# A change to a kernel

A Trainium2 kernel in raw Bass. Each change is traced through the code before it is run; then its result is given, and at the end why.

## The inputs

From the reference program:

~~~python
D_MODEL = 1024
BATCH = 1
SEQ = 1024
DEPTH = 2
N_A = DEPTH // 2
N_B = DEPTH - N_A
RET_HEADS = 4
RET_QK_DIM = D_MODEL // RET_HEADS
RET_V_DIM = 2 * D_MODEL // RET_HEADS
RET_CHUNK = 128
ROPE_BASE = 10000.0
RET_IN_WIDTH = 2 * RET_HEADS * RET_QK_DIM + 2 * RET_HEADS * RET_V_DIM
FOX_HEADS = 16
FOX_HEAD_DIM = D_MODEL // FOX_HEADS
Q_BLOCK = 128
FORGET_BIAS_CENTER = 2.0
D_FF = 4 * D_MODEL
EPS = 1e-6
MAX_POS_OFFSET = 4096
kernel_name = "yoco_retention_forgetting_attention_adaln"
_drawn_inputs = setup_inputs
def setup_inputs(seed: int = 0) -> dict:
    key = jax.random.key(seed)
    ks = jax.random.split(key, 24)
    f32 = jnp.float32
    D = D_MODEL
    def w(k, shape, fan_in, s=1.0):
        return jax.random.normal(k, shape, f32) * (s * fan_in ** -0.5)
    def gain(k, shape):
        return 1.0 + 0.02 * jax.random.normal(k, shape, f32)
    x = jax.random.normal(ks[0], (BATCH, SEQ, D), f32)
    c = jax.random.normal(ks[1], (BATCH, D), f32)
    offset = jax.random.randint(ks[2], (BATCH, 1), 0, MAX_POS_OFFSET, dtype=jnp.int32)
    positions = offset + jnp.arange(SEQ, dtype=jnp.int32)[None, :]
    return {
        "x": x,
        "c": c,
        "positions": positions,
        "norm_mix_gain": gain(ks[3], (DEPTH, D)),
        "norm_mlp_gain": gain(ks[4], (DEPTH, D)),
        "w_ada": w(ks[5], (DEPTH, D, 6 * D), D, 0.5),
        "b_ada": 0.02 * jax.random.normal(ks[6], (DEPTH, 6 * D), f32),
        "w_mlp_in": w(ks[7], (DEPTH, D, D_FF), D),
        "w_mlp_out": w(ks[8], (DEPTH, D_FF, D), D_FF),
        "ret_w_in": w(ks[9], (N_A, D, RET_IN_WIDTH), D),
        "ret_norm_gain": gain(ks[10], (N_A, RET_HEADS, RET_V_DIM)),
        "ret_w_out": w(ks[11], (N_A, RET_HEADS * RET_V_DIM, D), RET_HEADS * RET_V_DIM),
        "kv_norm_gain": gain(ks[12], (D,)),
        "kv_w_ada": w(ks[13], (D, 2 * D), D, 0.5),
        "kv_b_ada": 0.02 * jax.random.normal(ks[14], (2 * D,), f32),
        "kv_w": w(ks[15], (D, 2 * D + FOX_HEADS), D),
        "forget_bias": FORGET_BIAS_CENTER + 0.1 * jax.random.normal(ks[16], (FOX_HEADS,), f32),
        "k_norm_gain": gain(ks[17], (FOX_HEAD_DIM,)),
        "fox_w_in": w(ks[18], (N_B, D, 2 * D), D),
        "q_norm_gain": gain(ks[19], (N_B, FOX_HEAD_DIM)),
        "fox_w_out": w(ks[20], (N_B, D, D), D),
    }
def setup_inputs(seed=0):
    import zlib
    import numpy as np
    out = dict(_drawn_inputs(seed))
    spreads = {}
    factors = {'norm_mix_gain': 7.494,
     'norm_mlp_gain': 4.746,
     'ret_norm_gain': 8.0,
     'kv_norm_gain': 31.413,
     'kv_b_ada': 8.0,
     'forget_bias': 8.0,
     'k_norm_gain': 32.922,
     'q_norm_gain': 32.906}
    for name, (base, spread) in spreads.items():
        noise = np.random.default_rng([zlib.crc32(name.encode()), seed]).standard_normal(out[name].shape)
        drawn = base * np.exp(spread * noise) if base else spread * noise
        out[name] = __import__('jax').numpy.asarray(drawn.astype(out[name].dtype))
    for name, factor in factors.items():
        out[name] = (out[name] * factor).astype(out[name].dtype)
    return out
~~~

## The kernel

This version passes the check below. Parts that the changes do not touch are left out, as marked.

~~~python
from contextlib import ExitStack
import numpy as np
import concourse.bass as bass
from concourse import mybir
ALU = mybir.AluOpType
ACT = mybir.ActivationFunctionType
AX = mybir.AxisListType
F32 = mybir.dt.float32
F32R = mybir.dt.float32r
BF16 = mybir.dt.bfloat16
I32 = mybir.dt.int32
P = 128
D = 1024
S = 1024
KT = D // P
HALF = 512
RET_HEADS = 4
RET_DK = D // RET_HEADS
RET_DV = 2 * D // RET_HEADS
VT = RET_DV // P
FOX_HEADS = 16
FOX_DH = D // FOX_HEADS
# ... lines 23 to 32 left out
A_FK, A_FF, A_FV, A_FQ, A_OG, A_MLP1, A_OUT = 104, 112, 113, 129, 137, 145, 177
# ... lines 34 to 41 left out
class Tally:
    def __init__(self, sem):
        self.sem, self.n, self.run = sem, 0, 0
    def add(self, ins):
# ... lines 46 to 57 left out
def build(nc, x, vec_a, vec_b, forget_bias, positions, w_ada, kv_w_ada, w_mlp_in, w_mlp_out, ret_w_in,
          ret_w_out, kv_w, fox_w_in, fox_w_out, ret_decay, out):
    with ExitStack() as ctx:
        def sem(name):
            return ctx.enter_context(nc.semaphore(name))
        def sb(name, shape, dt=F32):
            return ctx.enter_context(nc.sbuf_tensor(name, shape, dt))
        def region(nbytes, *layouts):
            base, sets = nc.sbuf_base, []
            for layout in layouts:
                with ExitStack() as scope:
                    sets.append([scope.enter_context(nc.sbuf_tensor(n, s, d)) for n, s, d in layout])
                    assert nc.sbuf_base - base <= nbytes + 64, (layout[0][0], nc.sbuf_base - base)
# ... lines 71 to 77 stand in the diff
            [("rq", [P, 2, S], F32), ("rk", [P, 2, S], F32), ("rv", [P, 8, RET_DV], F32),
# ... lines 79 to 105 stand in the diff
        ada = sb("ada", [P, 112])
        bias_a = sb("bias_a", [P, 112])
        vec = sb("vec", [P, 67])
        c_act = sb("c_act", [P, KT])
        mod = sb("mod", [P, 5, KT])
        gain_now = sb("gain_now", [P, VT])
        neg_max = sb("neg_max", [P, 8])
        max_split = sb("max_split", [P, 16])
        x_sums = sb("x_sums", [P, 8])
        f_bias = sb("f_bias", [FOX_HEADS, 1])
        chunk_decay = sb("chunk_decay", [P, 1])
# ... lines 117 to 119 left out
        relu_out = misc[:, 2:4, :]
# ... lines 121 to 131 left out
        qk_hi = misc[:, 3:5, :].bitcast(F32R)
# ... lines 133 to 139 left out
        ps = ctx.enter_context(nc.psum_tensor("ps", [P, 4, 2, HALF], F32))
        pair = [ps[:, b, :, :].rearrange("p a n -> p (a n)") for b in range(4)]
# ... lines 142 to 146 left out
        def half(hf):
            return slice(hf * HALF, (hf + 1) * HALF)
# ... lines 149 to 154 left out
        def h_temp(b, pos):
            if b in (0, 3):
                return stage[:, pos % 4, 0:HALF]
            return misc[:, 2 + pos % 4 // 2, half(pos % 2)]
        def scratch(name, shape):
            return nc.dram_tensor(name, shape, F32, kind="Internal").ap()
        qk_s = scratch("qk_s", (16, P, S))
        g_s = scratch("g_s", (16, P, S))
        v_s = scratch("v_s", (S, 2 * D))
        fk_hi_s, fk_lo_s = scratch("fk_hi_s", (8, P, S)), scratch("fk_lo_s", (8, P, S))
        fq_hi_s, fq_lo_s = scratch("fq_hi_s", (8, P, S)), scratch("fq_lo_s", (8, P, S))
# ... lines 166 to 172 stand in the diff
        ada_first_loaded = [sem(f"ada_first_loaded{i}") for i in range(4)]
        ada_loaded = [sem(f"ada_loaded{i}") for i in range(2)]
        hi_done, lo_done = sem("hi_done"), sem("lo_done")
        w_begun = sem("w_begun")
        a_full, a_free = sem("a_full"), sem("a_free")
        d_full, d_free = sem("d_full"), sem("d_free")
        sq_ready, sq_used, stat_full = sem("sq_ready"), sem("sq_used"), sem("stat_full")
        var_ready, rstd_done = sem("var_ready"), sem("rstd_done")
        xn_ready, h_hi_done, h_lo_done = sem("xn_ready"), sem("h_hi_done"), sem("h_lo_done")
        dve_step = sem("dve_step")
        vec_ps, vec_sb, c_done, mod_done = sem("vec_ps"), sem("vec_sb"), sem("c_done"), sem("mod_done")
        ada_acc_done, ada_ps_done, ada_read = sem("ada_acc_done"), sem("ada_ps_done"), sem("ada_read")
# ... lines 185 to 190 stand in the diff
        ret_loaded = [sem(f"ret_loaded{i}") for i in range(2)]
        ret_first_loaded, ret_second_loaded, ret_g_loaded = (
            sem("ret_first_loaded"), sem("ret_second_loaded"), sem("ret_g_loaded"))
        kt_full, kt_done, kv_full = sem("kt_full"), sem("kt_done"), sem("kv_full")
# ... lines 195 to 200 left out
        f_exp, f_abs, f_ln, f_cum, f_saved = sem("f_exp"), sem("f_abs"), sem("f_ln"), sem("f_cum"), sem("f_saved")
        f_hi_done, f_lo_done = sem("f_hi_done"), sem("f_lo_done")
        qk_hi_done, qk_lo_done = sem("qk_hi_done"), sem("qk_lo_done")
        qk_hi_saved = [sem(f"qk_hi_saved{i}") for i in range(2)]
        fox_qk_loaded = [sem(f"fox_qk_loaded{i}") for i in range(3)]
        fox_v_loaded = [sem(f"fox_v_loaded{i}") for i in range(2)]
        first_qk_loaded, first_v_loaded, first_ones_set, second_qk_loaded = (
            sem("first_qk_loaded"), sem("first_v_loaded"), sem("first_ones_set"), sem("second_qk_loaded"))
        og_loaded = sem("og_loaded")
        s_full, s_read, max_split_done, max_loaded = (
# ... lines 211 to 217 stand in the diff
        fox_blocks = [(hf, b, max(P * b, HALF * hf), HALF * (hf + 1) - max(P * b, HALF * hf))
                      for hf, order in ((0, (0, 1, 2, 3)), (1, (0, 1, 7, 2, 6, 3, 5, 4))) for b in order]
        NF = len(fox_blocks)
        HF0 = 4
        def fox_tiles(h):
            if h == 0:
                return q1_first[:], k1_first[:], q2_first[:], k2_first[:]
            return tuple(t[:, h % 3, :] for t in (q1, k1, q2, k2))
        def head_parts(h):
            def head(src):
                return src[h // 2, h % 2 * 64:h % 2 * 64 + 64, :]
            a1, b1, a2, b2 = (t.bitcast(F32) for t in fox_tiles(h))
            return ((a1[0:64], head(fq_lo_s)), (a1[64:128], head(fq_hi_s)), (b1[0:64], head(fk_hi_s)),
                    (b1[64:128], head(fk_lo_s)), (a2[64:68], gate_q_s[h]), (b2[64:70], gate_k_s[h]),
                    (a2[0:64], head(fq_hi_s)), (b2[0:64], head(fk_hi_s)))
        def score_pair(h, t):
            return pair[(h * 9 + t) % 2 + (2 if h == 0 else 0)]
# ... lines 235 to 252 left out
        T_SLOT = 4
# ... lines 254 to 256 left out
        def _(sp):
            sp.dma_start(rows_a, vec_a).then_inc(small_loaded, 16)
            sp.dma_start(rows_b, vec_b).then_inc(small_loaded, 16)
            sp.dma_start(f_bias[:], forget_bias).then_inc(small_loaded, 16)
            def load_pair(p, slot, src, first=False):
                if not first:
                    sp.wait_ge(lo_done, p - 1)
                dst = w_raw[:, slot, :].rearrange("p (k m) -> p k m", k=src.shape[1])
                sp.dma_start(dst, src).then_inc(w_loaded[slot], 16)
            def in_pair(w, col):
                return in_w(w)[:, :, bass.ds(col, 256)]
            def out_pair(w, row, j):
                rows = w[bass.ds(row, 512), :].rearrange("(k p) n -> p k n", p=P)
                return rows[:, :, j * 512:(j + 1) * 512]
            def half_pair(w, j, col):
                return w[j * 512:(j + 1) * 512, bass.ds(col, 512)].rearrange("(k p) n -> p k n", p=P)
            def ada_load(chunk, k, w, col):
                sp.wait_ge(ada_acc_done, chunk * 8 + (k - 1))
                sp.dma_start(ada_raw[:, k % 2, :], w[k * P:(k + 1) * P, bass.ds(col, 1024)])\
                  .then_inc(ada_loaded[k % 2], 16)
            sp.wait_ge(stage_dma[6], 16)
            for n in range(4):
                c, k = n // 2, n % 2 * 4
                sp.dma_start(ada_first[:, 4 * n:4 * n + 4, :],
                             in_w(w_ada[0])[:, k:k + 4, c * D:(c + 1) * D]).then_inc(ada_first_loaded[n], 16)
            load_pair(0, 0, in_pair(ret_w_in, 0), first=True)
            sp.wait_ge(angle_ready, 1)
            load_pair(1, 1, in_pair(ret_w_in, 256), first=True)
            sp.wait_ge(sq_ready, 8)
            def body(p, srcs, chunk, w_a, col_a):
                for j in range(2):
                    load_pair(p + (2 + j), j, srcs[j])
                    for k in range(4 * j, 4 * j + 4):
                        ada_load(chunk, k, w_a, col_a)
            with sp.Fori(0, 3) as i:
# ... lines 292 to 294 left out
            with sp.Fori(0, 3) as i:
# ... lines 296 to 311 left out
            sp.dma_start(wf_raw, in_w(kv_w)[:, :, 2 * D:2 * D + FOX_HEADS]).then_inc(wf_loaded, 16)
# ... lines 313 to 321 left out
            def save_max(h):
                sp.wait_ge(s_read, h * 9 + 9)
                for n in range(2):
                    row = fox_tiles(h)[2][68 + n:69 + n, :].bitcast(F32)
                    sp.dma_start(row, max_rows[8 * n:8 * n + 8, :]).then_inc(max_loaded, 16)
            for g in range(2):
                for j in range(2):
                    load_pair(g * 2 + (W_FOX + j), j, out_pair(fox_w_out, g * 512, j))
                for h in range(9) if g == 0 else range(9, FOX_HEADS):
                    save_max(h)
                    if h == 0:
                        sp.wait_ge(a_full, A_MLP1)
                        for dst, src in head_parts(1)[:4]:
                            sp.dma_start(dst, src).then_inc(second_qk_loaded, 16)
            mlp_loads(W_MLP1, 1)
            for t in range(8):
                if t in (5, 7):
                    sp.wait_ge(out_copied, t // 2 - 1)
                else:
                    sp.wait_ge(a_free, A_OUT + (t if t < 5 else 5) + 1)
                sp.dma_start(out[t * P:(t + 1) * P, :], out_stage[:, t, :]).then_inc(out_done, 16)
            sp.wait_ge(out_done, 16 * 8)
        @block.gpsimd
        def _(pool):
            nc.gpsimd.memset(ident[:], 0.0).then_inc(const_step, 1)
            nc.gpsimd.memset(ident_b[:], 0.0).then_inc(const_step, 1)
            nc.gpsimd.memset(mask_b[:], 0.0).then_inc(const_step, 1)
            pool.wait_ge(const_step, 3)
            for m in (ident, ident_b):
                nc.gpsimd.affine_select(out=m[:], in_=m[:], compare_op=ALU.not_equal, fill=1.0, base=0,
                                        pattern=[[-1, P]], channel_multiplier=1).then_inc(const_ready, 1)
            nc.gpsimd.affine_select(out=mask_b[:], in_=mask_b[:], compare_op=ALU.is_ge, fill=MASK, base=0,
                                    pattern=[[-1, P]], channel_multiplier=1).then_inc(const_ready, 1)
# ... lines 355 to 358 left out
            def wait_run(waited, value):
                pool.wait_ge(const_ready, 3)
                pool.wait_ge(waited, value)
            def spill(slot, dst, waited, value):
                wait_run(waited, value)
                pool.dma_start(dst, stage[:, slot, :]).then_inc(stage_dma[slot], 16)
            def spill_v(dst, unit, a_base, order):
                for n in range(4):
                    slot = T_SLOT + n % 2
                    wait_run(a_free, unit * 8 + (a_base + 2 * n + 2))
# ... lines 369 to 390 left out
            for j in range(2):
                pool.wait_ge(stage_dma[T_SLOT + j], T_FK)
            pool.wait_ge(rot_done, 8)
            def load_decay(h, in_tile, q_tile, done):
                dec = ret_decay[bass.ds(h, 1)]
                for dst, src in ((in_tile[:, 0:P], dec[:, :, 0:P].rearrange("a p n -> p (a n)")),
                                 (in_tile[:, P:388], dec[:, :, 0:260].rearrange("a p n -> p (a n)")),
                                 (q_tile, dec[:, 0:1, 0:260].rearrange("a b n -> (a b n)").partition_broadcast(P))):
                    pool.dma_start(dst, src).then_inc(done, 16)
            load_decay(0, rdec_first, qdec_first, ret_first_loaded)
            for dst, src in ((rk_first[:], qk_s[8:10, :, 0:HALF].rearrange("a p n -> p a n")),
                             (rq_first[:], qk_s[0:2, :, 0:HALF].rearrange("a p n -> p a n")),
                             (rv_first[:], v_s[0:HALF, 0:RET_DV].rearrange("(b p) n -> p b n", p=P))):
                pool.dma_start(dst, src).then_inc(ret_first_loaded, 16)
# ... lines 405 to 409 left out
            def load_head(h):
                def tokens(src, first, hf):
                    return src[bass.ds(first, 2), :, hf * HALF:(hf + 1) * HALF].rearrange("a p n -> p a n")
                for hf in range(2):
                    cols = slice(hf * HALF, (hf + 1) * HALF)
                    pool.dma_start(rq[:, :, cols], tokens(qk_s, h * 2, hf)).then_inc(ret_loaded[hf], 16)
                    pool.dma_start(rk[:, :, cols], tokens(qk_s, h * 2 + 8, hf)).then_inc(ret_loaded[hf], 16)
# ... lines 417 to 419 left out
                    pool.dma_start(rv[:, 4 * hf:4 * hf + 4, :], rows).then_inc(ret_loaded[hf], 16)
            def load_gate(h):
                pool.dma_start(rg[:], g_s[bass.ds(h * VT, VT)].rearrange("a p n -> p a n"))\
                    .then_inc(ret_g_loaded, 16)
            upper = slice(HALF, S)
            for dst, src in ((rq[:, :, upper], qk_s[0:2, :, upper].rearrange("a p n -> p a n")),
                             (rk[:, :, upper], qk_s[8:10, :, upper].rearrange("a p n -> p a n")),
                             (rv[:, 4:8, :], v_s[upper, 0:RET_DV].rearrange("(b p) n -> p b n", p=P))):
                pool.dma_start(dst, src).then_inc(ret_second_loaded, 16)
# ... lines 429 to 431 left out
            with pool.Fori(1, RET_HEADS) as h:
                wait_run(d_full, h * 16 - 15)
                load_head(h)
                wait_run(y_used, h * 8)
# ... lines 436 to 450 stand in the diff
            for dst, at, row in ((gate_k_s, 0, f_hi_row), (gate_k_s, 1, f_lo_row), (gate_k_s, 2, plus_row),
                                 (gate_k_s, 3, plus_row), (gate_k_s, 4, plus_row), (gate_k_s, 5, plus_row),
# ... lines 453 to 459 stand in the diff
            def load_v(h):
                at = h % 2 * 64
                rows = fv_s.rearrange("(b p) n -> p b n", p=P)[:, :, h * 64:h * 64 + 64]
                dst, done = (fv_first, first_v_loaded) if h == 0 else (fv[:, h % 2], fox_v_loaded[h % 2])
                pool.dma_start(dst[:, :, at:at + 64], rows).then_inc(done, 16)
            def load_og(pr):
                pool.dma_start(fog[:], og_s[pr]).then_inc(og_loaded, 16)
            for j in range(4):
                pool.wait_ge(stage_dma[j], E_OG)
            for j in range(2):
                pool.wait_ge(stage_dma[T_SLOT + j], T_FQ)
                pool.wait_ge(qk_hi_saved[j], 128)
            pool.wait_ge(f_saved, 160)
# ... lines 473 to 501 left out
        def _(act):
            def log_and_exp():
                nc.scalar.preload_act_table_set("natural_log_exp_and_others")
            def prep(p, slot, first=False):
# ... lines 506 to 508 left out
                nc.scalar.activation(w_hi[:, slot, :], w_raw[:, slot, :], ACT.Copy).then_inc(hi_done, 1)
# ... lines 510 to 515 left out
            def root(n, src, dst, scale):
                act.wait_ge(stat_full, n)
                nc.scalar.activation(dst, src, ACT.Ln, scale=scale, bias=EPS).then_inc(var_ready, 1)
                act.wait_ge(var_ready, n)
                nc.scalar.activation(dst, dst, ACT.Exp, scale=-0.5).then_inc(rstd_done, 1)
# ... lines 521 to 543 left out
            def evac(job, j, par, slot_free, func=ACT.Copy):
                act.wait_ge(a_full, job + (j + 1))
                act.wait_ge(stage_dma[j], slot_free)
                nc.scalar.activation(stage[:, j, :], pair[par], func).then_inc(a_free, 1)
# ... lines 548 to 555 left out
            for f in range(KT):
                act.wait_ge(a_full, f + 1)
                nc.scalar.activation(xT[:, f, :], pair[f % 2], ACT.Copy).then_inc(a_free, 1)
# ... lines 559 to 562 left out
            nc.scalar.activation(cosT[:], cosT[:], ACT.Sin, scale=-1.0, bias=float(np.pi / 2)).then_inc(trig_done, 1)
# ... lines 564 to 572 left out
            def v_trip(i, w_base, a_base, t_base, stage_free, order, after=None):
# ... lines 574 to 576 left out
                for n, t in enumerate(order):
                    slot = T_SLOT + n // 2 % 2
                    act.wait_ge(a_full, i * 8 + (a_base + n + 1))
                    act.wait_ge(stage_dma[slot], i * 32 + (t_base + 16 * (n // 4)))
                    nc.scalar.activation(stage[:, slot, half(n % 2)], bank[t], ACT.Copy).then_inc(a_free, 1)
# ... lines 582 to 588 left out
            def ret_head(h, first=False):
                decay = rdec_first if first else rdec
                def keys(c):
                    act.wait_ge(kt_full, h * 3 + c + 1)
                    for b in range(2):
                        part, at = slice(b * C, b * C + C), 384 - P * b
                        m = nc.scalar.activation(k_tok[:, c % 2, part], bank[KT_BANK[c]][:, part], ACT.Copy,
                                                 scale=decay[:, at:at + 1])
# ... lines 597 to 606 left out
                def root(hf):
# ... lines 608 to 612 left out
                    nc.scalar.activation(rstd_ret, rstd_ret, ACT.Exp, scale=-0.5).then_inc(yrstd_done, 1)
# ... lines 614 to 648 left out
            def mlp(w_base, a_base, ready_base):
                def slice_(s, fin=False):
                    for j in range(4):
                        if j % 2 == 0:
                            prep(s * 4 + (w_base + j // 2 + 1), (j // 2 + 1) % 2)
                        act.wait_ge(a_full, s * 4 + (a_base + j + 1))
                        act.wait_ge(z_ready, s * 4 + (ready_base + j - 1))
                        nc.scalar.activation(relu_out[:, j % 2, :], pair[(a_base + j) % 2], ACT.Relu)\
                          .then_inc(a_free, 1)
                        act.wait_ge(a_free, s * 4 + (a_base + j + 1))
                        nc.scalar.activation(z_hi[:, j, :], relu_out[:, j % 2, :], ACT.Square)\
# ... lines 660 to 663 left out
                with act.Fori(0, 7) as s:
                    slice_(s)
                slice_(7, fin=True)
            mlp(W_MLP0, A_MLP0, Z_MLP0)
            next_input(2, 2, D_FOX, W_FK)
            def head_norm_phase(trips, w_base, a_base, slot_base, u_base):
                def evac_head(i, j):
                    evac(i * 4 + a_base, j, (a_base + j) % 2, i * 16 + slot_base)
# ... lines 672 to 679 stand in the diff
                    nc.scalar.activation(t, pair[2 + j % 2], ACT.Ln, bias=EPS).then_inc(hvar_ready, 1)
                    act.wait_ge(hvar_ready, i * 4 + (u_base + j + 1))
                    nc.scalar.activation(t, t, ACT.Exp, scale=-0.5).then_inc(hrstd_done, 1)
                def head_high(i, j):
                    act.wait_ge(hn_done, i * 4 + (u_base + j + 3))
                    act.wait_ge(qk_lo_done, i * 4 + (u_base + max(j - 1, 0)))
                    act.wait_ge(qk_hi_saved[j % 2], i * 32 + (u_base * 8 + j // 2 * 16))
                    nc.scalar.activation(qk_hi[:, j % 2, :], stage[:, j, :], ACT.Copy).then_inc(qk_hi_done, 1)
                with act.Fori(0, trips) as i:
# ... lines 689 to 710 left out
            nc.scalar.activation(misc[0:FOX_HEADS, 0, :], pair[A_FF % 2][0:FOX_HEADS, :], ACT.Identity,
                                 bias=f_bias[:, 0:1]).then_inc(a_free, 1)
# ... lines 713 to 720 left out
            act.wait_ge(a_full, A_FQ)
# ... lines 722 to 730 left out
            nc.scalar.activation(f_hi_row.bitcast(F32R), misc[0:FOX_HEADS, 0, :], ACT.Copy).then_inc(f_hi_done, 1)
            for j in range(2):
                act.wait_ge(stage_dma[T_SLOT + j], T_FQ)
# ... lines 734 to 742 left out
            def inverse_sum(h, n):
# ... lines 744 to 750 left out
                nc.scalar.activation(log_sum[sums, n, :], log_sum[sums, n, :], ACT.Exp, scale=-1.0).then_inc(inv_done, 1)
            def z_high(pr, n):
                cols = slice(HALF * n, HALF * (n + 1))
                act.wait_ge(y_gated, pr * 4 + n + 3)
                nc.scalar.activation(z_hi[:, pr % 4, cols], y_fox[:, cols], ACT.Copy).then_inc(z_hi_done, 1)
# ... lines 756 to 774 left out
            for t in (0, 1, 2, 3, 4, 6):
                act.wait_ge(a_full, A_OUT + t + 1)
                nc.scalar.activation(out_stage[:, t, :], pair[(A_OUT + t) % 2], ACT.Copy).then_inc(a_free, 1)
        @block.vector
        def _(dve):
            step = Tally(dve_step)
            TT, TS, STT = nc.vector.tensor_tensor, nc.vector.tensor_scalar, nc.vector.scalar_tensor_tensor
            def chain(ins):
                step.add(ins)
                dve.wait_ge(dve_step, step.now())
# ... lines 785 to 802 left out
            def ada_columns(chunk, src=ada_ps):
                dve.wait_ge(ada_ps_done, chunk + 1)
                cols = bass.ds(chunk * 8, 8)
                TT(ada[:, cols], src[:, 0:8], bias_a[:, cols], ALU.add).then_inc(ada_read, 1)
            def modulation(b, scale_at, gain_at):
                STT(out=mod[:, b, :], in0=ada[:, scale_at:scale_at + KT], scalar=1.0,
                    in1=vec[:, gain_at:gain_at + KT], op0=ALU.add, op1=ALU.mult).then_inc(mod_done, 1)
                dve.wait_ge(mod_done, b + 1)
            def scaled(b, pos):
                hf, k = h_item(b, pos)
                STT(out=h_temp(b, pos), in0=xT[:, k, half(hf)], scalar=mod[:, b, k:k + 1], in1=rstd[:, half(hf)],
                    op0=ALU.mult, op1=ALU.mult).then_inc(xn_ready, 1)
            def h_low(b, pos):
                hf, k = h_item(b, pos)
                dve.wait_ge(h_hi_done, 16 * b + pos + 1)
                STT(out=h_lo[:, k, half(hf)], in0=h_temp(b, pos), scalar=ada[:, H_SHIFT[b] + k:H_SHIFT[b] + k + 1],
                    in1=h_hi[:, k, half(hf)].bitcast(F32), op0=ALU.add, op1=ALU.subtract).then_inc(h_lo_done, 1)
            def normed(b, first, last):
                for pos in range(first, last):
                    scaled(b, pos)
                    if pos > first:
                        h_low(b, pos - 1)
# ... lines 825 to 834 stand in the diff
            dve.wait_ge(vec_sb, 2)
            TWO_PI = 2 * np.pi
            c1 = 6.28125
            c2 = float(np.float32(round((TWO_PI - c1) * 2 ** 20) / 2 ** 20))
            c3 = float(np.float32(TWO_PI - c1 - c2))
            MAGIC, PI = 1.5 * 2 ** 23, 3.1415925
            dve.wait_ge(pos_loaded, 16)
            posf, turns = misc[:, 4, :], misc[:, 3, :]
            angle = w_raw[:, 1, 0:S]
            chain(nc.vector.tensor_copy(posf, misc[:, 3, :].bitcast(I32)))
            chain(TS(angle, posf, vec[:, FREQ:FREQ + 1], None, ALU.mult))
            chain(TS(turns, angle, 1 / TWO_PI, MAGIC, ALU.mult, ALU.add))
            chain(TS(posf, turns, MAGIC, None, ALU.subtract))
            for c in (c1, c2, c3):
                chain(STT(out=angle, in0=posf, scalar=-c, in1=angle, op0=ALU.mult, op1=ALU.add))
# ... lines 850 to 856 left out
            STT(out=cosT[:], in0=sinT[:], scalar=-1.0, in1=sinT[:], op0=ALU.mult, op1=ALU.max).then_inc(angle_ready, 1)
# ... lines 858 to 871 left out
            def rotary(unit, j):
                dve.wait_ge(a_free, unit + (A_QK + j + 2))
# ... lines 874 to 880 left out
                TT(x2, x2, t1, ALU.add).then_inc(rot_done, 1)
# ... lines 882 to 904 left out
            def add_job(d_job, q, gate, ring):
                dve.wait_ge(d_full, d_job + (q + 1))
                x_half = xT[:, q % 8, half(q // 8)]
                STT(out=x_half, in0=bank[ring[q % 4]], scalar=ada[:, gate + q % 8:gate + q % 8 + 1],
                    in1=x_half, op0=ALU.mult, op1=ALU.add).then_inc(d_free, 1)
            def next_input(a, b, first, d_end, gate, ring, next_pair, scale_at, gain_at):
                def add(q):
# ... lines 912 to 936 left out
            def ret_head(h, add, first=False):
# ... lines 938 to 944 left out
                def scores(c):
                    dve.wait_ge(score_full, h * 4 + (c + 1))
                    TT(rs[:, c % 2, :], bank[4 + c % 2][:, 0:384], decay[:, 0:384], ALU.mult).then_inc(score_done, 1)
# ... lines 948 to 956 left out
                def state(c, d):
                    dve.wait_ge(kv_full, h * 6 + (2 * c + d + 1))
                    STT(out=ret_state[:, d, :], in0=ret_state[:, d, :], scalar=chunk_decay[:], in1=bank[6 + d],
                        op0=ALU.mult, op1=ALU.add).then_inc(state_done, 1)
                def z(hf, v):
                    cols = slice(hf * HALF, (hf + 1) * HALF)
# ... lines 963 to 967 left out
                    STT(out=z_ret[:, v % 2, :], in0=y_ret[:, v, :], scalar=gain_now[:, v:v + 1],
                        in1=rg[:, v, cols], op0=ALU.mult, op1=ALU.mult).then_inc(y_used, 1)
                    dve.wait_ge(y_used, h * 8 + (4 * hf + v + 1))
                    dve.wait_ge(yrstd_done, h * 2 + (hf + 1))
                    TT(z_ret[:, v % 2, :], z_ret[:, v % 2, :], rstd_ret, ALU.mult).then_inc(z_ready, 1)
                def z_low(hf, v):
                    cols = slice(hf * HALF, (hf + 1) * HALF)
# ... lines 975 to 978 left out
                def add_squares(hf, v):
# ... lines 980 to 983 left out
                    TT(y_acc, before, y_sq[:, v % 2, :], ALU.add).then_inc(ysq_added, 1)
# ... lines 985 to 1016 left out
            def whole_head(h, first=False):
                def add(q):
# ... lines 1019 to 1031 left out
            def mlp(w_base, a_base, d_base, z_base, ready_base, gate):
                def slice_(s, fin=False):
# ... lines 1034 to 1038 left out
                    for j in range(4):
                        if j % 2 == 0:
                            prep(s * 4 + (w_base + j // 2 + 1), (j // 2 + 1) % 2)
                        dve.wait_ge(a_free, s * 4 + (a_base + j + 1))
# ... lines 1043 to 1058 left out
            def head_norms(trips, w_base, a_base, u_base, gain_at):
                def apply(u, j):
                    dve.wait_ge(hrstd_done, u + (j + 1))
                    STT(out=stage[:, j, :], in0=stage[:, j, :], scalar=vec[:, gain_at:gain_at + 1],
                        in1=stage[:, T_SLOT + j % 2, :], op0=ALU.mult, op1=ALU.mult).then_inc(hn_done, 1)
                def low(u, j):
                    dve.wait_ge(qk_hi_done, u + (j + 1))
                    TT(stage[:, j, :], stage[:, j, :], qk_hi[:, j % 2, :].bitcast(F32), ALU.subtract)\
                        .then_inc(qk_lo_done, 1)
# ... lines 1068 to 1080 left out
            TT(wf_lo[:, :, 0:H16], wf_raw, wf_hi[:, :, 0:H16].bitcast(F32), ALU.subtract).then_inc(wf_lo_done, 1)
# ... lines 1082 to 1088 left out
            f_val, f_soft, f_one = (misc[0:H16, n, :] for n in (0, 1, 2))
            dve.wait_ge(a_free, A_FF + 1)
            STT(out=f_soft, in0=f_val, scalar=-1.0, in1=f_val, op0=ALU.mult, op1=ALU.max).then_inc(f_abs, 1)
            nc.vector.memset(f_one, 1.0)
            dve.wait_ge(f_ln, 1)
            chain(STT(out=f_soft, in0=f_val, scalar=0.0, in1=f_soft, op0=ALU.min, op1=ALU.subtract))
            nc.vector.tensor_tensor_scan(f_val, f_one, f_soft, 0.0, ALU.mult, ALU.add).then_inc(f_cum, 1)
            nc.vector.memset(minus_row, -1.0).then_inc(f_lo_done, 1)
            dve.wait_ge(f_hi_done, 1)
            TT(f_lo_row, f_val, f_hi_row, ALU.subtract).then_inc(f_lo_done, 1)
            chain(TS(vec[:, QG:QG + 1], vec[:, QG:QG + 1], float(FOX_DH) ** -0.5, None, ALU.mult))
            for j in range(2):
                dve.wait_ge(stage_dma[T_SLOT + j], T_FQ)
            head_norms(2, W_FQ, A_FQ, 8, QG)
# ... lines 1103 to 1110 stand in the diff
                dve.wait_ge(max_split_done, h * 2 + 1)
                TT(max_split[:, 8:16], neg_max[:], max_split[:, 0:8], ALU.subtract).then_inc(max_split_done, 1)
            def copy_max(h):
                dve.wait_ge(s_full, h * 9 + 9)
                nc.vector.tensor_copy(max_rows, score_pair(h, 8)[0:16, 0:P]).then_inc(s_read, 1)
            def y_gate(h, n):
                cols = slice(HALF * n, HALF * (n + 1))
                mine, sums = (slice(64 * p, 64 * p + 64) for p in (h % 2, 1 - h % 2))
# ... lines 1119 to 1122 left out
                TT(y_fox[mine, cols], bank[6 + n][mine, :], log_sum[sums, n, :], ALU.mult).then_inc(y_read, 1)
# ... lines 1124 to 1126 left out
                TT(y_fox[mine, cols], y_fox[mine, cols], fog[mine, cols], ALU.mult).then_inc(y_gated, 1)
            def z_low(pr, n):
                cols = slice(HALF * n, HALF * (n + 1))
                dve.wait_ge(z_hi_done, Z_FOX + pr * 2 + n + 1)
                TT(z_lo[:, pr % 4, cols], y_fox[:, cols], z_hi[:, pr % 4, cols].bitcast(F32), ALU.subtract)\
# ... lines 1132 to 1138 left out
            for t in range(4, 8):
                row_max(0, t)
            split_max(0)
            prep(W_OG + 4, 0)
            copy_max(0)
# ... lines 1144 to 1149 stand in the diff
                        row_max(h + 1, t)
            for h in range(FOX_HEADS):
                if h % 8 == 0:
                    next_max(h, (0, 1))
                    y_gate(h, 0)
# ... lines 1155 to 1183 left out
            for t in (5, 7):
                dve.wait_ge(a_full, A_OUT + t + 1)
                nc.vector.tensor_copy(out_stage[:, t, :], pair[(A_OUT + t) % 2]).then_inc(out_copied, 1)
        @block.tensor
        def _(pe):
            MM = nc.tensor.matmul
            def split_product(outs, hi, lo, b_hi, b_lo, k, last_k, begin, end):
                first, last = k == 0, k == last_k
                for hf in range(2):
                    cols = slice(hf * HALF, (hf + 1) * HALF)
# ... lines 1194 to 1197 left out
                for hf in range(2):
                    cols = slice(hf * HALF, (hf + 1) * HALF)
# ... lines 1200 to 1202 left out
            def in_unit(p, slot, u, a_job, a_par):
                if u == 0:
                    pe.wait_ge(lo_done, p + 1)
                pe.wait_ge(a_free, a_job - 1)
# ... lines 1207 to 1238 left out
            def norm_sums(a, hf):
# ... lines 1240 to 1246 left out
                m.then_inc(stat_full, 1)
# ... lines 1248 to 1259 left out
            pe.wait_ge(const_ready, 3)
# ... lines 1261 to 1263 left out
            for f in range(KT):
                if f >= 2:
                    pe.wait_ge(a_free, f - 1)
# ... lines 1267 to 1273 left out
            pe.wait_ge(a_free, KT - 1)
# ... lines 1275 to 1278 left out
            m.then_inc(stat_full, 1)
            ada_sums(1)
            def v_unit(i, w_base, a_base, order, between=None, upper_free=None):
                for slot in range(2):
                    pe.wait_ge(lo_done, i * 2 + (w_base + slot + 1))
                    for n, t in enumerate(order):
                        if slot == 0 and n in (0, 2):
                            pe.wait_ge(a_free, i * 8 + (a_base - (n == 0)))
# ... lines 1287 to 1289 left out
                        for k in range(4):
                            kt, cols = slot * 4 + k, slice(k * HALF, (k + 1) * HALF)
# ... lines 1292 to 1298 left out
                        if slot == 1 and t == 5 and between:
                            pe.wait_ge(a_free, i * 8 + (a_base + 1))
                            between()
            def in_two_units(p, slot, a_job, a_par, b, between=None):
                pe.wait_ge(lo_done, p + 1)
                outs = [(bank[2 * par], bank[2 * par + 1]) for par in (a_par, (a_par + 1) % 2)]
                for hf in range(2):
                    both = [(k, (0, 1)) for k in range(KT - 3 * hf)]
                    steps = both + [(k, (u,)) for u in range(2) for k in range(len(both), KT)]
                    for k, units in steps:
# ... lines 1309 to 1311 left out
                        for u in units:
                            if hf == 0 and k == 0:
                                pe.wait_ge(a_free, a_job - 1 + u)
# ... lines 1315 to 1353 left out
            def ret_head(h, after=None, first=False):
# ... lines 1355 to 1371 left out
                def score(c):
# ... lines 1373 to 1380 left out
                    q, k, _ = of(c)
# ... lines 1382 to 1386 left out
                def state(c):
                    if c == 0 and first:
                        pe.wait_ge(a_free, A_MLP0)
# ... lines 1390 to 1422 left out
                def y_sums(hf):
                    pe.wait_ge(ysq_added, h * 6 + (3 * hf + 3))
                    MM(bank[7 if hf else 4], mean_all[:], y_acc, start=True, stop=True).then_inc(yvar_full, 1)
# ... lines 1426 to 1453 left out
            with pe.Fori(1, RET_HEADS - 1) as h:
                ret_head(h)
            ret_head(RET_HEADS - 1, sums_after(1))
            def mlp(w_base, a_base, d_base, z_base, b, between, after):
                def slice_(s, between=None, after=None):
                    in_two_units(s * 4 + w_base, 0, s * 4 + a_base, a_base % 2, b, between)
                    for j in (2, 3):
                        in_unit(s * 4 + (w_base + 1), 1, j % 2, s * 4 + (a_base + j), (a_base + j) % 2)
# ... lines 1462 to 1464 left out
                slice_(0, between)
                with pe.Fori(1, 7) as s:
                    slice_(s)
                slice_(7, None, after)
# ... lines 1469 to 1480 stand in the diff
            pe.wait_ge(a_free, A_FF - 1)
            for k in range(KT):
                split_product((bank[2 * (A_FF % 2)], bank[2 * (A_FF % 2) + 1]), wf_hi[:, k, :], wf_lo[:, k, :],
                              h_hi, h_lo, k, KT - 1, None, a_full)
            with pe.Fori(0, 2) as i:
                v_unit(i, W_FV, A_FV, FV_ORDER, upper_free=(hvar_ready, 8))
            with pe.Fori(0, 2) as i:
                in_body(i, W_FQ, A_FQ, lambda j: head_sums(i * 4 + 8, j), 3)
            def score_tile(h, t):
                job, i = h * 9 + t, 7 - t
                a1, b1, a2, b2 = fox_tiles(h)
# ... lines 1492 to 1496 left out
                if t == 0 and h == 1:
                    pe.wait_ge(second_qk_loaded, 64)
                    pe.wait_ge(a_free, A_MLP1)
                if t == 0 and h == 9:
                    pe.wait_ge(d_free, D_FOX + 17)
                if job >= 2:
                    pe.wait_ge(s_read, job - 1)
                dst, mine, w = score_pair(h, t), slice(i * P, (i + 1) * P), P * (i + 1)
                chunks = [(c, min(w, c + HALF)) for c in range(0, w, HALF)]
# ... lines 1506 to 1513 stand in the diff
                nc.tensor.transpose(score_pair(h, 8)[0:16, 0:P], max_split[:], ident[:]).then_inc(s_full, 1)
            def logits(h, n):
                hf, b, q0, w = fox_blocks[n]
                e = h * NF + n
                a1, b1, a2, b2 = fox_tiles(h)
# ... lines 1519 to 1522 left out
                dst, keys, cols = bank[4 + e % 2][:, 0:w], slice(b * P, (b + 1) * P), slice(q0, q0 + w)
                on_edge = b >= 4 * hf
                MM(dst, b1[:, keys], a1[:, cols], start=True, stop=False)
                m = MM(dst, b2[0:70, keys], a2[0:70, cols], start=False, stop=not on_edge)
# ... lines 1527 to 1529 left out
            def values(h, n):
# ... lines 1531 to 1538 left out
                if n == 0 and h == 1:
                    pe.wait_ge(ones_set, 2)
# ... lines 1541 to 1552 left out
            for h in range(FOX_HEADS):
# ... lines 1554 to 1563 left out
                if h % 8 == 7:
                    g = h // 8
                    pe.wait_ge(s_read, min(h + 2, FOX_HEADS) * 9)
# ... lines 1567 to 1569 left out
            def out_transpose(t):
                if t == 7:
                    pe.wait_ge(out_copied, 1)
                else:
                    pe.wait_ge(a_free, A_OUT + t - 1)
# ... lines 1575 to 1588 left out
def kernel(x, c, positions, norm_mix_gain, norm_mlp_gain, w_ada, b_ada, w_mlp_in, w_mlp_out, ret_w_in,
# ... lines 1590 to 1593 left out
    half = RET_DK // 2
# ... lines 1595 to 1621 left out
~~~

## The check

Each version is built for the chip and then run in the instruction-level simulator with its race detector on. The run must end, and the outputs must be finite and agree with the reference within bounds. A version can fail by a data race, a semaphore race, a deadlock, NaN or inf, wrong values, a read of memory that it has not written, or a refusal by the build. The simulator fills memory that was never written with NaN and refuses most reads of bytes that still belong to an earlier tile. The race detector takes semaphore waits and drains, with what follows from them, as order. Queue order serves between TensorE's matmuls and transposes, except in the row-tile case below; on another engine it does not order a compute instruction's write after an earlier compute instruction's read, whatever the distance. It also counts as data races, when nothing orders them, two engines on one PSUM bank and 32-partition quadrant, reads included; two matmuls from different row tiles of one tiling mode into one bank and quadrant; and two Pool instructions in which different Q7 cores both read or both write the same 16 partitions, the cores being counted from each operand's start partition. A wait on an engine's compute instruction covers its earlier compute instructions. Most reads of SBUF or PSUM bytes last written under another tensor's name are refused, padding included.

## Change 1, to the kernel above

~~~diff
--- before.py
+++ after.py
@@ -71,7 +71,7 @@
             sb(f"region_of_{layouts[0][0][0]}", [P, nbytes // 4])
             return sets
         xT = sb("xT", [P, KT, S])
-        ((h_hi, h_lo), (rq, rk, rv, rg, rdec, qdec, rs, k_tok, qd), (q1, k1, q2, k2, fv, fog), (out_stage,),
+        ((h_hi, h_lo), (rq, rk, rv, rg, rdec, qdec, rs, k_tok, qd), (q1, k1, q2, k2, fv, fog, row_mask), (out_stage,),
          (ada_first,)) = region(
             64 * 1024,
             [("h_hi", [P, KT, S], F32R), ("h_lo", [P, KT, S], F32R)],
@@ -79,27 +79,28 @@
              ("rg", [P, VT, S], F32), ("rdec", [P, 388], F32), ("qdec", [P, 260], F32),
              ("rs", [P, 2, 384], F32), ("k_tok", [P, 2, HALF], F32), ("qd", [P, 2, 768], F32)],
             [("q1", [P, 3, S], F32R), ("k1", [P, 3, S], F32R), ("q2", [P, 3, S], F32R), ("k2", [P, 3, S], F32R),
-             ("fv", [P, 2, 8, P], F32), ("fog", [P, S], F32)],
+             ("fv", [P, 2, 8, P], F32), ("fog", [P, S], F32), ("row_mask", [P, S], BF16)],
             [("out_stage", [P, 8, S], F32)],
             [("ada_first", [P, 2 * KT, S], F32)])
         (z_hi, z_lo), (stage, cosT, sinT), (_, wf_hi, wf_lo), (_, q2_first, k2_first), (
-            _, rq_first, rk_first, rv_first) = region(
+            _, rq_first, rk_first, rv_first), (_, sq_high) = region(
             32 * 1024,
             [("z_hi", [P, 4, S], F32R), ("z_lo", [P, 4, S], F32R)],
             [("stage", [P, 6, S], F32), ("cosT", [P, S], F32), ("sinT", [P, S], F32)],
             [("under_stage", [P, 6, S], F32), ("wf_hi", [P, KT, P], F32R), ("wf_lo", [P, KT, P], F32R)],
             [("above_first", [P, 6, S], F32), ("q2_first", [P, S], F32R), ("k2_first", [P, S], F32R)],
             [("above_ret", [P, 4, S], F32), ("rq_first", [P, 2, HALF], F32), ("rk_first", [P, 2, HALF], F32),
-             ("rv_first", [P, 4, RET_DV], F32)])
+             ("rv_first", [P, 4, RET_DV], F32)],
+            [("above_sq", [P, 4, S], F32), ("sq_high", [P, 2, S], F32R)])
         w_raw = sb("w_raw", [P, 2, 2048])
         w_hi = sb("w_hi", [P, 2, 2048], F32R)
         w_lo = sb("w_lo", [P, 2, 2048], F32R)
-        (misc,), (q1_first, k1_first) = region(
-            20 * 1024, [("misc", [P, 5, S], F32)], [("q1_first", [P, S], F32R), ("k1_first", [P, S], F32R)])
+        (misc,), (sq_low,), (q1_first, k1_first) = region(
+            20 * 1024, [("misc", [P, 5, S], F32)], [("sq_low", [P, 2, S], F32R)], [("q1_first", [P, S], F32R), ("k1_first", [P, S], F32R)])
         low_tiles = sb("low_tiles", [P, 2, S])
         ident = sb("ident", [P, P])
         mean_all = sb("mean_all", [P, P])
-        mean_head = sb("mean_head", [P, P])
+        mean_head = sb("mean_head", [P, P], F32R)
         one_col = sb("one_col", [P, 1])
         ident_b = sb("ident_b", [P, P], BF16)
         mask_b = sb("mask_b", [P, P], BF16)
@@ -166,7 +167,7 @@
         og_s = scratch("og_s", (8, P, S))
         fv_s = scratch("fv_s", (S, D))
         gate_k_s, gate_q_s = scratch("gate_k_s", (FOX_HEADS, 6, S)), scratch("gate_q_s", (FOX_HEADS, 4, S))
-        const_step, const_ready = sem("const_step"), sem("const_ready")
+        const_step, const_ready, mean_ready = sem("const_step"), sem("const_ready"), sem("mean_ready")
         small_loaded, pos_loaded, wf_loaded = sem("small_loaded"), sem("pos_loaded"), sem("wf_loaded")
         stage_dma = [sem(f"stage_dma{i}") for i in range(8)]
         w_loaded = [sem(f"w_loaded{i}") for i in range(2)]
@@ -185,6 +186,7 @@
         angle_ready, trig_done = sem("angle_ready"), sem("trig_done")
         rot_done = sem("rot_done")
         hsq_ready, hsum_full = sem("hsq_ready"), sem("hsum_full")
+        hsq_step, hsq_low_ready = sem("hsq_step"), sem("hsq_low_ready")
         hvar_ready, hrstd_done = sem("hvar_ready"), sem("hrstd_done")
         hn_done = sem("hn_done")
         z_ready, z_hi_done, z_lo_done = sem("z_ready"), sem("z_hi_done"), sem("z_lo_done")
@@ -211,7 +213,7 @@
             sem("s_full"), sem("s_read"), sem("max_split_done"), sem("max_loaded"))
         st_full, exp_done, pv_done = sem("st_full"), sem("exp_done"), sem("pv_done")
         log_done, inv_done, y_read, y_gated = sem("log_done"), sem("inv_done"), sem("y_read"), sem("y_gated")
-        ones_set = sem("ones_set")
+        ones_set, row_mask_set = sem("ones_set"), sem("row_mask_set")
         out_copied, out_done = sem("out_copied"), sem("out_done")
         C = 2 * P
         KT_BANK = (7, 4, 5)
@@ -436,15 +438,36 @@
                 load_gate(h)
             sum_squares(1)
             sum_squares(2)
-            def spill_heads(hi_s, lo_s, u_base):
-                with pool.Fori(0, 2) as i:
-                    for j in range(4):
-                        wait_run(qk_hi_done, i * 4 + (u_base + j + 1))
-                        pool.dma_start(hi_s[bass.ds(i * 4 + j, 1)].rearrange("a p n -> p (a n)"),
-                                       qk_hi[:, j % 2, :].bitcast(F32)).then_inc(qk_hi_saved[j % 2], 16)
-                        spill(j, lo_s[bass.ds(i * 4 + j, 1)].rearrange("a p n -> p (a n)"),
-                              qk_lo_done, i * 4 + (u_base + j + 1))
-            spill_heads(fk_hi_s, fk_lo_s, 0)
+            def spill_heads(hi_s, lo_s, a_base, u_base):
+                def low_squares(i, j):
+                    pool.wait_ge(a_free, i * 4 + (a_base + j + 1))
+                    if i or j >= 2:
+                        pool.wait_ge(hsum_full, i * 4 + (u_base + j - 1))
+                    sq = misc[:, j % 2, :]
+                    nc.gpsimd.tensor_tensor(sq, stage[:, j, :], stage[:, j, :], ALU.mult).then_inc(hsq_step, 1)
+                    pool.wait_ge(hsq_step, i * 4 + (u_base + j + 1))
+                    pool.wait_ge(hsq_ready, i * 4 + (u_base + j + 1))
+                    nc.gpsimd.tensor_tensor(sq_low[:, j % 2, :], sq, sq_high[:, j % 2, :].bitcast(F32), ALU.subtract)\
+                        .then_inc(hsq_low_ready, 1)
+                def save(i, j):
+                    wait_run(qk_hi_done, i * 4 + (u_base + j + 1))
+                    pool.dma_start(hi_s[bass.ds(i * 4 + j, 1)].rearrange("a p n -> p (a n)"),
+                                   qk_hi[:, j % 2, :].bitcast(F32)).then_inc(qk_hi_saved[j % 2], 16)
+                    spill(j, lo_s[bass.ds(i * 4 + j, 1)].rearrange("a p n -> p (a n)"),
+                          qk_lo_done, i * 4 + (u_base + j + 1))
+                def trip(i):
+                    low_squares(i, 0)
+                    low_squares(i, 1)
+                    low_squares(i, 2)
+                    save(i, 0)
+                    save(i, 1)
+                    low_squares(i, 3)
+                    save(i, 2)
+                    save(i, 3)
+                for i in range(2):
+                    trip(i)
+            pool.wait_ge(stat_full, 6)
+            spill_heads(fk_hi_s, fk_lo_s, A_FK, 0)
             with pool.Fori(0, 2) as i:
                 spill_v(fv_s, i, A_FV, FV_ORDER)
             pool.wait_ge(f_lo_done, 2)
@@ -453,7 +476,8 @@
                                  (gate_q_s, 0, minus_row), (gate_q_s, 1, minus_row), (gate_q_s, 2, f_hi_row),
                                  (gate_q_s, 3, f_lo_row)):
                 pool.dma_start(dst[:, at, :], row).then_inc(f_saved, 16)
-            spill_heads(fq_hi_s, fq_lo_s, 8)
+            pool.wait_ge(f_saved, 160)
+            spill_heads(fq_hi_s, fq_lo_s, A_FQ, 8)
             def load_qk(h, done, first=0):
                 for dst, src in head_parts(h)[first:]:
                     pool.dma_start(dst, src).then_inc(done, 16)
@@ -672,8 +696,7 @@
                 def head_squares(i, j):
                     act.wait_ge(a_free, i * 4 + (a_base + j + 1))
                     act.wait_ge(hn_done, i * 4 + (u_base + j + 1))
-                    nc.scalar.activation(stage[:, T_SLOT + j % 2, :], stage[:, j, :], ACT.Square)\
-                      .then_inc(hsq_ready, 1)
+                    nc.scalar.activation(sq_high[:, j % 2, :], stage[:, j, :], ACT.Square).then_inc(hsq_ready, 1)
                 def head_root(i, j):
                     t = stage[:, T_SLOT + j % 2, :]
                     act.wait_ge(hsum_full, i * 4 + (u_base + j + 1))
@@ -825,10 +848,12 @@
                 h_low(b, last - 1)
             nc.vector.memset(one_col[:], 1.0).then_inc(d_free, 1)
             nc.vector.memset(neg_max[:], 0.0).then_inc(hn_done, 2)
-            chain(nc.vector.memset(mean_head[:], 0.0))
-            nc.vector.memset(mean_head[0:64, 0:64], 1.0 / FOX_DH)
-            nc.vector.memset(mean_head[64:128, 64:128], 1.0 / FOX_DH)
+            plain = w_raw[:, 0, 0:P]
+            chain(nc.vector.memset(plain, 0.0))
+            nc.vector.memset(plain[0:64, 0:64], 1.0 / FOX_DH)
+            nc.vector.memset(plain[64:128, 64:128], 1.0 / FOX_DH)
             chain(nc.vector.memset(mean_all[:], 1.0 / D))
+            nc.vector.tensor_copy(mean_head[:], plain).then_inc(mean_ready, 1)
             dve.wait_ge(vec_ps, 2)
             nc.vector.tensor_copy(bias_a[:], bank[7][:, 0:112]).then_inc(vec_sb, 1)
             nc.vector.tensor_copy(vec[:], bank[7][:, 128:195]).then_inc(vec_sb, 1)
@@ -1103,8 +1128,14 @@
             def row_max(h, t):
                 dve.wait_ge(s_full, h * 9 + t + 1)
                 i = 7 - t
-                nc.vector.tensor_reduce(neg_max[:, i:i + 1], score_pair(h, t)[:, 0:P * (i + 1)],
-                                        AX.X, ALU.max, negate=True).then_inc(s_read, 1)
+                tile, w = score_pair(h, t), P * (i + 1)
+                if h == 0:
+                    nc.vector.tensor_reduce(neg_max[:, i:i + 1], tile[:, 0:w], AX.X, ALU.max, negate=True)\
+                        .then_inc(s_read, 1)
+                else:
+                    nc.vector.tensor_tensor_reduce(out=tile[:, 0:w], in0=tile[:, 0:w], in1=row_mask[:, S - w:S],
+                                                   scale=-1.0, scalar=3e38, op0=ALU.add, op1=ALU.min,
+                                                   accum_out=neg_max[:, i:i + 1]).then_inc(s_read, 1)
             def split_max(h):
                 dve.wait_ge(s_read, h * 9 + 8)
                 nc.vector.tensor_copy(max_split[:, 0:8].bitcast(F32R), neg_max[:]).then_inc(max_split_done, 1)
@@ -1144,6 +1175,9 @@
             dve.wait_ge(a_full, A_MLP1)
             nc.vector.memset(fv[:, 1, :, 0:64], 1.0).then_inc(ones_set, 1)
             nc.vector.memset(fv[:, 0, :, 64:128], 1.0).then_inc(ones_set, 1)
+            nc.vector.memset(row_mask[:, 0:S - P], 0.0).then_inc(row_mask_set, 1)
+            nc.vector.tensor_copy(row_mask[:, S - P:S], mask_b[:]).then_inc(row_mask_set, 1)
+            dve.wait_ge(row_mask_set, 2)
             def next_max(h, tiles):
                 if h + 1 < FOX_HEADS:
                     for t in tiles:
@@ -1469,12 +1503,14 @@
             mlp(W_MLP0, A_MLP0, D_MLP0, Z_MLP0, 1, sums_between(1), sums_after(2))
             def head_sums(u, j):
                 pe.wait_ge(hsq_ready, u + (j + 1))
+                pe.wait_ge(hsq_low_ready, u + (j + 1))
                 if j >= 2:
                     pe.wait_ge(hvar_ready, u + (j - 1))
                 for hf in range(2):
-                    cols = slice(hf * HALF, (hf + 1) * HALF)
-                    m = MM(pair[2 + j % 2][:, cols], mean_head[:], stage[:, T_SLOT + j % 2, cols], start=True, stop=True)
+                    MM(pair[2 + j % 2][:, half(hf)], mean_head[:], sq_high[:, j % 2, half(hf)], start=True, stop=False)
+                    m = MM(pair[2 + j % 2][:, half(hf)], mean_head[:], sq_low[:, j % 2, half(hf)], start=False, stop=True)
                 m.then_inc(hsum_full, 1)
+            pe.wait_ge(mean_ready, 1)
             for i in range(2):
                 in_body(i, W_FK, A_FK, lambda j: head_sums(i * 4, j), 2, sums_between(2) if i == 0 else None)
             pe.wait_ge(wf_lo_done, 1)
@@ -1506,8 +1542,10 @@
                 for c0, c1 in chunks:
                     MM(dst[:, c0:c1], a1[:, mine], b1[:, c0:c1], start=True, stop=False)
                 for c0, c1 in chunks:
-                    MM(dst[:, c0:c1], a2[0:68, mine], b2[0:68, c0:c1], start=False, stop=c1 < w)
-                MM(dst[:, w - P:w], ident_b[:], mask_b[:], start=False, stop=True).then_inc(s_full, 1)
+                    m = MM(dst[:, c0:c1], a2[0:68, mine], b2[0:68, c0:c1], start=False, stop=h > 0 or c1 < w)
+                if h == 0:
+                    m = MM(dst[:, w - P:w], ident_b[:], mask_b[:], start=False, stop=True)
+                m.then_inc(s_full, 1)
             def max_transpose(h):
                 pe.wait_ge(max_split_done, h * 2 + 2)
                 pe.wait_ge(s_read, h * 9 + 7)
~~~

### Trace

1. Hunks in order.
   - The 64 KiB region gains `row_mask` [P,S] BF16.
   - The 32 KiB region gains a layout `above_sq`, `sq_high` (bytes 16-24 KiB, those of `stage[:, 4:6]`).
   - The `misc` region gains `sq_low` (bytes 0-8 KiB, those of `misc[:, 0:2]`). `mean_head` becomes F32R.
   - New semaphores: `mean_ready`, `hsq_step`, `hsq_low_ready`, `row_mask_set`.
   - Pool: `spill_heads` is unrolled and gains `low_squares`, with new waits on `stat_full` 6 and `f_saved` 160.
   - ScalarE: `head_squares` writes `sq_high`.
   - DVE start: `plain = w_raw[:, 0, 0:P]` is filled and copied into `mean_head`.
   - DVE `row_max`: for h > 0, a `tensor_tensor_reduce` with `row_mask`. Two instructions fill `row_mask`.
   - PE: `head_sums` uses two products per half and waits `hsq_low_ready`, and PE waits `mean_ready` once before the FK sums; `score_tile` drops the mask matmul for h > 0.

2. Space. The third layout is 4·12 KiB = 48 KiB, plus `fv` 8, `fog` 4 and `row_mask` 2, which makes 62 KiB of 64. `sq_high` ends at 24 KiB of 32 and `sq_low` at 8 of 20. All fit.

3. `sq_low` and names. Pool writes `misc[:, j % 2, :]` as `misc`, waits `hsq_step`, reads it as `misc`, and writes the same bytes as `sq_low`. PE reads them as `sq_low`, so the last writer's name matches. The `hsq_step` targets run 1..8 with u_base 0 and 9..16 with u_base 8, one increment each. Reuse: for j=2, i=0, Pool waits `hsum_full` 1, which is head 0's sums. For i=1, j=0 it waits `u_base+3`, which is sum index 2, the last user of slot 0. These agree.

4. `sq_high`. ScalarE writes it after `hn_done >= j+1`. The count starts at 2, so j=2 waits for 3, which is apply 0, the last reader of that stage slot. Pool and PE read it under its own name, and `head_root` overwrites the bytes as `stage` after `hsum_full`, which follows `hsq_low_ready`. Those readers are therefore finished, and DVE then reads `stage` after ScalarE wrote it as `stage`.

5. Does `low_squares` read `stage[:, j]` while DVE's `apply` rewrites it? `apply` waits `hrstd_done`, which needs `hsum_full`, which needs `hsq_low_ready`, incremented after Pool's read. It is ordered.

6. Deadlock of Pool's order: squares 0,1,2, save 0, save 1, squares 3. `save(1)` waits `qk_hi_done` 2, whose `head_high(1)` wants `hn_done` 4, that is apply 1. Nothing printed there needs sum 3. The calls of `low` on DVE and the trip order on ScalarE lie in left-out lines. The printed waits form no cycle. In trip 1, `head_high(1,0)` wants `qk_hi_saved[0]` 32, both saves of trip 0, which Pool issued earlier.

7. `misc[:, 0:2]` against the forget gate. ScalarE writes `misc[0:FOX_HEADS, 0, :]` in the FF step after the FK roots, which waited up to `hsum_full` 8. Before FQ, Pool has passed `f_lo_done` 2, whose `TT(f_lo_row, f_val, f_hi_row` is the last printed reader of `f_val`, and `f_saved` 160, which is ten DMAs of 16. `q1_first` and `k1_first` reuse the bytes after `qk_hi_saved` 128, which lies behind the last `hsum_full`. The definitions of `rstd` and of the square sums are left out, so whether they lie in `misc` cannot be checked here.

8. `mean_head`. `chain(nc.vector.memset(plain, 0.0))`, two block memsets, a chained memset of `mean_all`, then `tensor_copy(mean_head[:], plain)`. Within DVE the chain wait covers the earlier memsets, so the copy reads finished data, and `mean_ready` reaches PE before the first sums.

9. Who else touches `w_raw[:, 0, 0:P]` at this time? SP issues `load_pair(0, 0, in_pair(ret_w_in, 0), first=True)`, whose destination is `w_raw[:, slot, :]` with slot 0, all 2048 columns. With `first=True` the wait on `lo_done` is skipped. The SP waits before it are `sp.wait_ge(stage_dma[6], 16)` and nothing else printed; `sp.wait_ge(angle_ready, 1)` comes after it, ahead of `load_pair(1, 1, ...)` only. That wait protects slot 1, which holds DVE's `angle = w_raw[:, 1, 0:S]`. Slot 0 had no DVE scratch in the old code, so it needed none.

10. Could `stage_dma[6]` carry an order from DVE's copy? The semaphore counts DMA completions (`.then_inc(stage_dma[slot], 16)`), and the value 16 is its first. Its issuer at the start is in left-out lines. The only increments DVE makes during this setup are `d_free` 1, `hn_done` 2, `dve_step` and `mean_ready`; the last follows the copy, and its printed waiter is PE ahead of the FK sums, long after. `dve_step` is waited by DVE itself. Nothing printed lets SP's DMA learn that `tensor_copy(mean_head[:], plain)` has read `plain`. `w_loaded[0]` orders the DMA before `prep`, not the memsets before the DMA.

11. So the DMA's write and DVE's three memsets are an unordered write pair, and the DMA's write against the copy's read is an unordered read. The Trainium skill's overview says engines run in parallel and synchronise only through semaphores, so DVE being early in time gives no order. If the DMA landed first, `mean_head` would hold weights or the weights zeros; the detector objects regardless of timing.

12. Remaining places. `row_mask`: filled after `a_full` A_MLP1, behind PE's last OG read of `h_lo`; `row_mask_set` 2 precedes its readers. `mask_b` came from Pool under `const_ready` 3, which PE waited on long before. `tensor_tensor_reduce` takes one PSUM input and one SBUF input, so the PSUM page's limit of one PSUM tensor input holds; out is fp32 in PSUM. min over −(s + mask) equals the negated max. Slice `row_mask[:, S - w:S]` puts the masked P columns at the tile's end, as the dropped matmul did at `w - P:w`.

13. `score_tile` stop flags: for h > 0 each chunk stops at its second product, and `m` is the last chunk's, so `s_full` follows every chunk on PE in order. For h = 0 the mask matmul still closes the last chunk.

14. Forecast: the head-sum and row-max rewrites look consistent. The scratch `plain` in `w_raw` slot 0 is written and read by DVE while SP's first weight load goes to the same bytes with no wait between. The race should be reported at the start of the kernel, on every schedule, unless the unseen issuer of `stage_dma[6]` happens to wait on DVE, for which no printed increment gives a sign.

Verdict before the run: it fails with a data race (chance of passing: 14 in 100).

### Result

The version failed with a data race.

~~~text
RaceCondition: Single-core race (core 0)
WRITE(w_raw) without proper synchronization with prior op READ(w_raw) which is DVE instruction #7, but this WRITE is only synchronized with DVE instructions through #0. The current op is SDMA packets on HWDGE queue of SP (qSPDynamicHW) engines 0,1,2,3,4,5,6,7,8,9,10,11,12,13,14,15 (#7 on engine 0).
Prior Instruction I-3704 : DVE TensorCopy wait:S[dve_step]>=2 out=[dt.float32r@mean_head_set:[[128, 128], [1, 128]]] in=[dt.float32@w_raw_set:[[4096, 128], [1, 128]]]  update:S[mean_ready]++1
Current Instruction I-60 :  SP DMACopy out=[dt.float32@w_raw_set:[[4096, 128], [256, 8], [1, 256]]] in=[dt.float32@ret_w_in_set:[[6144, 128], [786432, 8], [1, 256]]] queue=qSPDynamicHW mode=Copy oob_is_err=True cce_op=AluOpType.bypass single_packet=False ant_dge_precooked=True  update:S[w_loaded0]+=16
~~~

## Trying a fix

Step 9 found it: SP's `load_pair(0, 0, ...)` is I-60, writing `w_raw` slot 0; DVE #7, I-3704, is the copy that reads `plain` there. SP knows DVE only through #0. It needs a wait on that copy's `mean_ready`, which covers the memsets too; slot 1 already has `angle_ready`.

~~~diff
--- before.py
+++ after.py
@@ -282,4 +282,5 @@
                 sp.dma_start(ada_first[:, 4 * n:4 * n + 4, :],
                              in_w(w_ada[0])[:, k:k + 4, c * D:(c + 1) * D]).then_inc(ada_first_loaded[n], 16)
+            sp.wait_ge(mean_ready, 1)
             load_pair(0, 0, in_pair(ret_w_in, 0), first=True)
             sp.wait_ge(angle_ready, 1)
~~~

`mean_ready` rises once, when the copy ends, and a wait on it covers the five memsets printed before it. Those instructions show no wait on SP, so no cycle appears, and no count or space changes. The remaining risk is a fault hidden until now in the head sums, the reuse of `misc` or `row_max`, since left-out lines settle part of each. The printed waits there agree, so passing is likely. Chance of passing: 77 in 100.

The patched version deadlocked.

~~~text
DeadlockException: Deadlock detected!
simulate(): machine quiescent with 18 timeline(s) still parked — deadlock:
  Core 0: PE waits for PL, PL waits for PE.
  The program has branches, so an instruction said to be still to come may never run.
  Core 0: PE is stuck at I-9860 (Matmult, kernel.py:1511): hsq_low_ready (Sem151) is 0 and must be >= 1. PL I-9
~~~

### A second try, on top of the first

The first cause was right and its race is gone; the deadlock it hid now shows. PE is stuck at `head_sums`' first product with `hsq_low_ready` 0, wanting 1; the message breaks off at Pool's instruction. Pool has thus not finished its first `low_squares`. Before it, Pool's only printed wait there that PE itself feeds is the change's `pool.wait_ge(stat_full, 6)`. The first norm's printed increment stands once, outside any loop, and `norm_sums(a, hf)` adds one per half. Likely 1 + 2 + 2 = 5 have come, and the sixth belongs to the fourth norm, beyond this product. Nothing is lost without the line: `a_free` at A_FK + 1 follows the evacuation of a unit whose products need both halves of input 2, hence its sums. A guessed smaller count would add nothing, so the line goes.

~~~diff
--- before.py
+++ after.py
@@ -468,5 +468,4 @@
                 for i in range(2):
                     trip(i)
-            pool.wait_ge(stat_full, 6)
             spill_heads(fk_hi_s, fk_lo_s, A_FK, 0)
             with pool.Fori(0, 2) as i:
~~~

Without the `stat_full` wait, Pool goes on to `a_free` A_FK + 1, which ScalarE gives before its first `head_squares`, so `hsq_low_ready` can rise and PE goes on. PE's reads of the old squares precede that unit's `a_full`, so rewriting `misc` stays ordered. The risks are a left-out reader of `misc[:, 0:2]`, a later cycle between Pool's saves and squares, and the row maxima, none of which has yet run. Chance of passing: 66 in 100.

The patched version passed the check.

The run confirms that both faults are gone in the simulator; on a chip the patched version was not run. The patch cures both. The first weight load gives up its overlap with DVE's setup up to the copy; the split head sums and row maxima stay. "The five memsets printed before it" is false: six precede the copy. The norm count, and the order left to `a_free`, rested partly on left-out lines.

## Why change 1 failed

Step 11's rule decides the race: engines synchronise only through semaphores. The old code filled `mean_head` directly and had no DVE scratch in slot 0, so the first load needed no guard there. The hazard is real on a chip: a load landing between the memsets and the copy would put weights into `mean_head`, and one landing before the memsets would lose weights to them. Whether timing would let that happen was not run.

The second fault is a cycle of waits. The Trainium skill's page "Debugging Trainium Hangs" counts an unsatisfiable set of waits among the causes of a hang. Pool asked for a sixth count of `stat_full` before its first `low_squares`, while PE, which alone raises that count, waited in `head_sums` for what `low_squares` gives. A wait must not ask its producer for a count that lies behind the producer's own wait for something that the waiter gives only after this wait. The old `head_sums` did not wait for Pool, and the old Pool code had no wait on `stat_full` 6 there.

The trace in hindsight. The verdict was right, and steps 9 to 11 decided it. The message settles the doubt of step 10 about the unseen issuer of `stage_dma[6]`: SP had no order after DVE's copy. Step 10's list of DVE's setup increments leaves out the two on `vec_sb`; they follow the copy and could have carried the order, but the message shows that none reached SP's load.

Step 1 listed the wait on `stat_full` 6, but no step counted whether 6 is reached before the FK sums, which themselves wait for Pool's `hsq_low_ready`. Step 6 looked for a deadlock only from `low_squares` on, so its "The printed waits form no cycle" is false with that wait included, and step 14's "look consistent" is shown false for the head sums: once the race was cured, Pool and PE deadlocked. The count rests partly on left-out lines, yet the two-way wait was printed and called for that check. The pass of the patched version shows no other deadlock in step 6's order, and no race in `misc` of the kind that step 7 left open, in the simulator.

To carry over. When a change borrows part of a buffer as scratch, find the next writer of those bytes, a DMA included, and check that semaphore waits order it after the scratch's last reader; a wait that stands only ahead of the neighbouring slot's later load does not cover it. When a change makes two engines wait on each other, count whether each awaited value is reached before its producer stops for what the waiter gives only later.
